# A change to a kernel

A Trainium2 kernel in raw Bass. Each change is traced through the code before it is run; then its result is given, and at the end why.

## The inputs

From the reference program:

~~~python
D_MODEL = 1024
BATCH = 1
SEQ = 1024
DEPTH = 2
DEC_BATCH = 8
DEC_SEQ = 8
PAST_LEN = 8192
PAGE_SIZE = 128
N_EVEN = (DEPTH + 1) // 2
N_ODD = DEPTH // 2
HEAD_DIM = 64
SB_HEADS = 8
SB_WIDTH = SB_HEADS * HEAD_DIM
SB_BLOCK = 128
SSM_WIDTH = D_MODEL // 2
SSM_GROUP = 16
SSM_GROUPS = SSM_WIDTH // SSM_GROUP
SSM_STATE = 64
DIL_PATTERNS = ((128, 1), (512, 4), (2048, 16))
DIL_HEADS = 4
DIL_WIDTH = DIL_HEADS * HEAD_DIM
DIL_BLOCK = 128
ML_HEADS = 4
ML_HEAD_DIM = 128
ML_WIDTH = ML_HEADS * ML_HEAD_DIM
ML_CHUNK = 64
D_FF = 4 * D_MODEL
ROPE_THETA = 10000.0
LN_EPS = 1e-5
DN_ALPHA = (2 * DEPTH) ** 0.25
DN_BETA = (8 * DEPTH) ** -0.25
EVEN_IN = 3 * SB_WIDTH + SSM_WIDTH
EVEN_OUT = SB_WIDTH + SSM_WIDTH
ODD_IN = 3 * len(DIL_PATTERNS) * DIL_WIDTH + 4 * ML_WIDTH + 2 * ML_HEADS
ODD_OUT = DIL_WIDTH + ML_WIDTH
kernel_name = "hybrid_sb_s5_dilated_mlstm_step"
~~~

The reference program's inputs, by name, type and shape:

~~~text
x_prompt: float32 [1, 1024, 1024]
x_sample: float32 [8, 8, 1024]
cache_sb_kv: float32 [1, 640, 128, 2, 8, 64]
state_ssm: float32 [1, 8, 2, 32, 64]
cache_dil0_kv: float32 [1, 8, 128, 2, 4, 64]
cache_dil1_kv: float32 [1, 8, 512, 2, 4, 64]
cache_dil2_kv: float32 [1, 8, 2048, 2, 4, 64]
state_mlstm_c: float32 [1, 8, 4, 128, 128]
state_mlstm_n: float32 [1, 8, 4, 128]
state_mlstm_m: float32 [1, 8, 4]
page_table: int32 [8, 64]
w_in_even: float32 [1, 1024, 2048]
w_out_even: float32 [1, 1024, 1024]
sb_bias: float32 [1, 8]
ssm_lambda_re: float32 [1, 32, 64]
ssm_lambda_im: float32 [1, 32, 64]
ssm_log_dt: float32 [1, 32]
ssm_b_re: float32 [1, 32, 64, 16]
ssm_b_im: float32 [1, 32, 64, 16]
ssm_c_re: float32 [1, 32, 16, 64]
ssm_c_im: float32 [1, 32, 16, 64]
ssm_d: float32 [1, 32, 16]
ssm_w_glu: float32 [1, 512, 512]
w_in_odd: float32 [1, 1024, 4360]
w_out_odd: float32 [1, 768, 1024]
mlstm_b_if: float32 [1, 2, 4]
ln_mix_g: float32 [2, 1024]
ln_mix_b: float32 [2, 1024]
ln_ffn_g: float32 [2, 1024]
ln_ffn_b: float32 [2, 1024]
ffn_w1: float32 [2, 1024, 4096]
ffn_w2: float32 [2, 4096, 1024]
~~~

## The kernel

This version passes the check below. Parts that the changes do not touch are left out, as marked.

~~~python
from contextlib import ExitStack
import numpy as np
import concourse.bass as bass
import concourse.mybir as mybir
F32 = mybir.dt.float32
I32 = mybir.dt.int32
F32R = mybir.dt.float32r
ALU = mybir.AluOpType
ACT = mybir.ActivationFunctionType
AX = mybir.AxisListType
P = 128
SEQ = 1024
DB, DS = 8, 8
NSMP = DB * DS
NT = SEQ + NSMP
D = 1024
KD = D // P
TT = 9
# ... lines 19 to 29 left out
def next_left(nc):
    return (nc._sbuf_addr_for_side("left") + 31) // 32 * 32
class Kernel:
    def __init__(self, nc, io, ctx):
        self.nc, self.io, self.ctx = nc, io, ctx
        self.ident = ctx.enter_context(nc.sbuf_tensor("ident", [P, P], F32))
        self.eps = ctx.enter_context(nc.sbuf_tensor("eps", [P, 1], F32))
        self.sems, self.late = [], []
        self.x = self.xT = None
        self.x_given = [io["x_prompt"][0, t * P:(t + 1) * P, :] for t in range(TT - 1)] + [io["x_sample"].rearrange("b s d -> (b s) d")]
# ... lines 40 to 46 left out
        return self.nc.alloc_sbuf_tensor_at(name, [P, KD, NT], F32R, offset=self.xT_at)
    def sem(self, name):
        self.sems.append(self.nc.alloc_semaphore(name))
        return self.sems[-1]
    def late_sem(self, name, value):
        sem = self.nc.alloc_semaphore(name)
# ... lines 53 to 56 left out
        self.sems = []
        self.nc.all_engine_barrier()
class HighWeights:
    def __init__(self, raw_at, first, second):
        self.raw_at, self.pieces = raw_at, (first, second)
# ... lines 62 to 65 left out
    def __init__(self, K, name, shape, source, side="right", at=None):
        self.K, self.source, self.ctx = K, source, ExitStack()
        if at is None:
            self.w = self.ctx.enter_context(K.nc.sbuf_tensor(name, shape, F32, side=side))
        else:
            self.w = K.nc.alloc_sbuf_tensor_at(name, shape, F32, offset=at)
        self.ready = K.nc.alloc_semaphore(name + "_ld")
    def start(self, sp):
        w = self.w[:, :, :] if len(self.w.shape) == 3 else self.w[:, :].rearrange("p (k n) -> p k n", n=self.source.shape[-1])
        sp.dma_start(w, self.source).then_inc(self.ready, 16)
# ... lines 76 to 79 left out
def load_exp_and_ln(nc):
    nc.scalar.add_instruction(mybir.InstLoadActFuncSet(name=nc.get_next_instruction_name(), act_func_set_id=EXP_AND_LN,
                                                       engine=mybir.EngineType.Activation, ins=[], outs=[]))
class Chain:
    def __init__(self, eng, sem, base=0):
        self.eng, self.sem, self.n, self.base = eng, sem, 0, base
    def __call__(self, ins):
        self.n += 1
        ins.then_inc(self.sem, 1)
        self.eng.wait_ge(self.sem, self.base + self.n)
# ... lines 90 to 93 left out
def turn_and_project(K, T, xH, xL, qT_at, uT_at):
    nc, io = K.nc, K.io
    w_in = io["w_in_even"][0].rearrange("(k p) n -> p k n", p=P)
    RING, PIECES, NB = 4, 4, 6
    PK = KD // PIECES
    with ExitStack() as ctx:
        sb = lambda name, shape, dt=F32: ctx.enter_context(nc.sbuf_tensor("pe_" + name, shape, dt))
        at = lambda name, offset, dt: nc.alloc_sbuf_tensor_at("pe_" + name, [P, KD, HALF], dt, offset=offset)
# ... lines 102 to 108 left out
        banks = [ctx.enter_context(nc.psum_tensor(f"pe_b{i}", [P, 512], F32)) for i in range(NB)]
# ... lines 110 to 278 left out
def stick_prompt(K, T, I, space):
    nc, io = K.nc, K.io
    NB = SEQ // P
# ... lines 282 to 285 left out
        sb = lambda name, shape: ctx.enter_context(nc.sbuf_tensor("sp_" + name, shape, F32))
# ... lines 287 to 292 left out
        loaded, cleared, logits, left, read, summed, weights, turned, out_done, out_copied, kept = (
            K.sem("sp_" + n) for n in ("ld", "clr", "lg", "left", "read", "sum", "w", "trn", "od", "oc", "kept"))
# ... lines 295 to 453 left out
    def __init__(self, K, ctx):
        self.K = K
        sb = lambda name, shape, dt=F32: ctx.enter_context(K.nc.sbuf_tensor("si_" + name, shape, dt, side="right"))
        self.table = sb("table", [1, DB * NPAGES], I32)
        self.bias, self.mask = sb("bias", [P, 1]), sb("mask", [P, 2, 4, NSMP])
        self.hmask, self.sel = sb("hmask", [P, 2, P]), sb("sel", [P, 4, 2 * DS])
        self.table_loaded, self.loaded, self.cleared = K.sem("si_tab"), K.sem("si_ld"), K.sem("si_clr")
        self.kv_loaded = [[K.sem(f"si_kv{i}_{b}") for b in range(2)] for i in range(SLOTS)]
        self.cache = K.io["cache_sb_kv"][0].rearrange("n (p r) c h d -> n p r (c h d)", r=2)
        self.kv = []
# ... lines 464 to 467 left out
        io = self.K.io
        sp.dma_start(self.table[:, :], io["page_table"].rearrange("b n -> (b n)").rearrange("(a n) -> a n", a=1)).then_inc(self.table_loaded, 16)
        for c, b, at, src in row_blocks():
# ... lines 471 to 475 left out
        for c, b, at, src in row_blocks():
# ... lines 477 to 493 left out
    nc, io = K.nc, K.io
    with ExitStack() as ctx:
        sb = lambda name, shape, dt=F32: ctx.enter_context(nc.sbuf_tensor("ss_" + name, shape, dt))
        more = sb("kv", [P, LOOSE, 4, 2 * HW])
        I.kv += [more[:, i] for i in range(LOOSE)]
        kv, kv_loaded, bias, mask, hmask, sel = I.kv, I.kv_loaded, I.bias, I.mask, I.hmask, I.sel
        kT = sb("kT", [P, 2, 4, 2, 2, PAIRS, 2])
        z, l, left = sb("z", [P, 2, 2 * PAGE]), sb("l", [P, 3, 2 * PAGE + 1]), sb("left", [P, 3, 2 * PAGE + 1])
# ... lines 502 to 506 left out
        pair = om[:, 0, :]
# ... lines 508 to 511 left out
        S = {n: K.sem("ss_" + n) for n in (
            "set", "qbd", "zn", "dve", "wn", "wnt", "wntc", "pvn", "newacc", "k_turned", "logits",
            "share", "kept", "summed", "weights", "w_turned", "wT_ready", "pv_done", "om", "sel", "out", "znc", "nkept", "nsh")}
# ... lines 515 to 735 left out
SG, SC, SS = 32, 16, 64
SJ = SG * SS // P
# ... lines 738 to 744 left out
LC = DS
# ... lines 746 to 749 left out
class SpaceInputs:
    def __init__(self, K, ctx):
        self.K = K
        sb = lambda name, shape: ctx.enter_context(K.nc.sbuf_tensor("s5i_" + name, shape, F32, side="right"))
        self.lam, self.ldt, self.ssm_d = sb("lam", [P, 2, SJ]), sb("ldt", [P, SJ]), sb("d", [P, 4])
        self.bn = sb("bn", [P, 2, SJ, SC])
        self.loaded = K.nc.alloc_semaphore("s5i_ld")
    LOADS = 7
    def load(self, sp):
        io, ld = self.K.io, self.loaded
        flat = lambda n: io[n][0].rearrange("g p -> (g p)").rearrange("(j p) -> p j", p=P)
        with self.K.nc.allow_non_contiguous_dma(reason="small"):
# ... lines 762 to 770 left out
    def __init__(self, K, I, ctx):
        self.K, self.I = K, I
        sb = lambda name, shape: ctx.enter_context(K.nc.sbuf_tensor("s5f_" + name, shape, F32))
        self.cf, self.pw = sb("cf", [P, 24, SJ]), sb("pw", [P, 2, LC + 1, SJ])
        self.bb, self.tmpb = sb("bb", [P, 2, SJ, SC]), sb("tmpb", [P, SJ, SC])
        self.E = K.xT[:, 4:8, :].rearrange("p a b -> p (a b)")[:, 0:2 * SJ * NCH].rearrange("p (r j k) -> p r j k", r=2, j=SJ)
        self.m8 = self.cf[:, 3, :]
        self.dt_set, self.lrdt_set, self.mag_set, self.red_set, self.trig_set, self.own = (
            K.sem("s5f_" + n) for n in ("dt", "lrdt", "mag", "red", "trig", "own"))
# ... lines 780 to 783 left out
        (dt, lrdt, mag, m8, den, rden, am1, t0, t1, t2, gr, gi, th, n_, red, ab, sn, cs_) = self.parts()
# ... lines 785 to 789 left out
        a.activation(m8, lrdt, ACT.Exp, scale=float(LC)).then_inc(self.mag_set, 1)
# ... lines 791 to 796 left out
        (dt, lrdt, mag, m8, den, rden, am1, t0, t1, t2, gr, gi, th, n_, red, ab, sn, cs_) = self.parts()
        lr, li, own = self.I.lam[:, 0, :], self.I.lam[:, 1, :], self.own
# ... lines 799 to 891 left out
    nc, io = K.nc, K.io
# ... lines 893 to 895 left out
        sb = lambda name, shape, dt=F32: ctx.enter_context(nc.sbuf_tensor("s5_" + name, shape, dt))
# ... lines 897 to 910 left out
        outs = work[0:2 * DB, 0, 0:SJ * P].rearrange("p (j s) -> p j s", j=SJ)
# ... lines 912 to 914 left out
        W = LC * SJ * SC
# ... lines 916 to 918 left out
        G = [g.rearrange("p (r n) -> p r n", r=2) for g in (work[:, 0, 0:2 * QUARTER * NCH],
                                                            cpad[:, :, :, :].rearrange("p r j c -> p (r j c)"))]
        banks = [ctx.enter_context(nc.psum_tensor(f"s5_b{i}", [P, 512], F32)) for i in range(8)]
        xb, kb, tb = banks[0:4], banks[4:6], banks[6:8]
        y_set = [banks[4:7], banks[0:3]]
        S = {n: K.sem("s5_" + n) for n in ("h0ld", "cld", "padz", "kz", "caz", "own", "wr", "wi",
                                           "cturn", "cS", "hturn", "h0", "wturn", "bT", "kd", "KT", "xd", "xc", "cat", "ca",
                                           "tapped", "rin", "pin", "scan", "pback", "Hset", "Hn", "yd", "yc", "lastr", "fin", "fturn", "osem", "sto")}
# ... lines 927 to 1081 left out
                    v.sem_inc(S["fin"], 1)
# ... lines 1083 to 1189 left out
    nc, io = K.nc, K.io
# ... lines 1191 to 1193 left out
        sb = lambda name, shape: ctx.enter_context(nc.sbuf_tensor("gp_" + name, shape, F32))
        wg, sq, y = T["wg"], sb("sq", [P, 4, NT]), sb("y", [P, 4, NT])
        banks = [ctx.enter_context(nc.psum_tensor(f"gp_b{i}", [P, 512], F32)) for i in range(8)]
        cubic, sig, gelu, done, gates, fin = (K.sem("gp_" + n) for n in ("cub", "sig", "gelu", "done", "gate", "fin"))
# ... lines 1198 to 1252 left out
def project_and_norm(K, tag, weights, kt, residual, gain, bias, high_part, low, ahead, given=None, high_w=None):
    nc, io = K.nc, K.io
    LAG = 2
    with ExitStack() as ctx:
        sb = lambda name, shape: ctx.enter_context(nc.sbuf_tensor(f"{tag}_{name}", shape, F32))
# ... lines 1258 to 1268 left out
        centred, scaled, normed, turned, high, split = (K.sem(f"{tag}_{n}") for n in ("cen", "scl", "nrm", "trn", "high", "low"))
# ... lines 1270 to 1453 left out
def feed_forward(K, tag, layer, xH, xL, first_w1, gain, bias, rows, ahead=None):
    nc, io = K.nc, K.io
    w1d = io["ffn_w1"][layer].rearrange("(k p) n -> p k n", p=P)
    w2d = io["ffn_w2"][layer].rearrange("(c f p) n -> c p f n", f=FC // P, p=P)
    UP, DOWN = KF * 3, 2 * TT
    flat = lambda ap: ap.rearrange("p a b -> p (a b)")
    HSLOTS = 3
    with ExitStack() as ctx:
        sb = lambda name, shape, dt=F32: ctx.enter_context(nc.sbuf_tensor(f"{tag}_{name}", shape, dt))
# ... lines 1463 to 1477 left out
        dn_b = [ctx.enter_context(nc.psum_tensor(f"{tag}_d{i}", [P, 512], F32)) for i in range(4)]
# ... lines 1479 to 1784 left out
WINDOWS = ((128, 1), (512, 4), (2048, 16))
DILH = 4
DW = DILH * HD
# ... lines 1788 to 1794 left out
    r, at = t * P // (SEQ // step), t * P % (SEQ // step)
    return slice(at * step + r, (at + P - 1) * step + r + 1, step)
def dilated_project(K, G, g, weights, ahead):
    nc, io = K.nc, K.io
# ... lines 1799 to 1802 left out
    with ExitStack() as ctx:
        sb = lambda name, shape: ctx.enter_context(nc.sbuf_tensor(tag + name, shape, F32))
# ... lines 1805 to 1812 left out
        v_b = [ctx.enter_context(nc.psum_tensor(f"{tag}ps_v{i}", [P, 512], F32)) for i in range(2)]
# ... lines 1814 to 1950 left out
def dilated_both(K, G, g, weights, ahead):
# ... lines 1952 to 1959 left out
    with ExitStack() as ctx:
        sb = lambda name, shape: ctx.enter_context(nc.sbuf_tensor(tag + name, shape, F32))
        ps = lambda name, shape: ctx.enter_context(nc.psum_tensor(f"{tag}ps_{name}", shape, F32))
# ... lines 1963 to 1997 left out
        with nc.Block() as block:
# ... lines 1999 to 2095 left out
            def _(v):
# ... lines 2097 to 2119 left out
                def scale(u):
# ... lines 2121 to 2231 left out
def last_prompt_and_rows(K, G, weights, next_weights, first_keys):
# ... lines 2233 to 2235 left out
    NTL, ZN = SEQ // P, 3
# ... lines 2237 to 2239 left out
    Mrow, cols, wold = G["Mrow"], G["cols"], G["wold"]
    with ExitStack() as ctx:
        sb = lambda name, shape: ctx.enter_context(nc.sbuf_tensor(tag + name, shape, F32))
        ps = lambda name, shape: ctx.enter_context(nc.psum_tensor(f"{tag}ps_{name}", shape, F32))
        z, pT = sb("z", [P, ZN, DILH, 2 * P]), sb("pT", [P, 2, DILH, 2 * P])
        mask = sb("mask", [P, 2 * P])
# ... lines 2246 to 2248 left out
        banks = [ps(f"r{i}", [P, 512]) for i in range(4)]
        mask_ld, logits, z_ready, m_ready, exps, probs, lse_ready, w_turned, pT_ready, out_done, o_copied, l_turned, l_copied, own, lg = (
# ... lines 2251 to 2256 left out
        wif, bif, selh = row("wif", [P, KD, 32 + MH]), row("bif", [MH, 2]), row("selh", [MH, MH, P])
        reset, x, l, B, g_, d0 = (row(n, [MH, NT]) for n in ("reset", "x", "l", "B", "g", "d0"))
        gs, before, end_m, ends, one, m_out, wo = (row(n, [MH, NSMP]) for n in ("gs", "bf", "em", "ends", "one", "mo", "wo"))
        R = row("R", [P, NT])
        ld, pe_s, dv, ac, st, zeroed = (K.sem("mr_" + n) for n in ("ld", "pe", "dv", "ac", "st", "zero"))
# ... lines 2262 to 2268 stand in the diff
            @block.sync
            def _(sp):
                sp.dma_start(mask[:, :], io["c_bandmask"][1]).then_inc(mask_ld, 16)
# ... lines 2272 to 2288 left out
            def _(pe):
# ... lines 2290 to 2321 left out
                def gates():
                    pe.wait_ge(ld, 96)
                    for n, (n0, nn) in enumerate(N_SLICES):
                        for k in range(KD):
                            mm = pe.matmul(banks[n][0:32 + MH, 0:nn], wif[:, k, :], K.xT[:, k, n0:n0 + nn],
                                           start=(k == 0), stop=(k == KD - 1))
                        mm.then_inc(pe_s, 1)
# ... lines 2329 to 2338 stand in the diff
                    pe.wait_ge(keys_kept, KEYS)
                    for t in range(TT):
                        r = rows_of(t)
                        pe.transpose(banks[t // 4][0:r, (t % 4) * P:(t % 4 + 1) * P], R[:, t * P:t * P + r], K.ident[:, :])
# ... lines 2343 to 2361 left out
            def _(v):
# ... lines 2363 to 2375 left out
                def scale(u):
# ... lines 2377 to 2502 left out
def dilated_combine(K, tag, oT, lse, cT, slices, beside=None):
    nc, io = K.nc, K.io
    ntok = cT.shape[2]
    with ExitStack() as ctx:
# ... lines 2507 to 2514 left out
        if beside:
            mkT, first_keys, w_keys, w_next = beside
            key_b = [ctx.enter_context(nc.psum_tensor(f"{tag}k{i}", [P, 512], F32)) for i in range(2)]
            keys_done, keys_kept, moved = (K.sem(tag + n) for n in ("kd", "kk", "mv"))
        with nc.Block() as block:
# ... lines 2520 to 2589 left out
            def _(pe):
# ... lines 2591 to 2600 left out
                for i, (pair, n0, nn) in enumerate(units):
                    if i >= 2:
                        pe.wait_ge(us, i - 1)
                    for g in range(3):
                        rows = slice(32 * g, 32 * g + DILH)
# ... lines 2606 to 2610 left out
MH, MD = 4, 128
# ... lines 2612 to 2616 left out
def mlstm_project(K, G, first_slab):
    nc, io = K.nc, K.io
    w_in = io["w_in_odd"][0].rearrange("(k p) n -> p k n", p=P)
    mqT, mkT, kn, ve, og = G["mqT"], G["mkT"], G["kn"], G["ve"], G["og"]
# ... lines 2621 to 2638 left out
    NB = 4
    groups = range(3)
    NK = P + NSMP
    NKV = 3 * DB
    per_class = [min(WINDOWS[g][1], DS) for g in groups]
    rows = [io[f"cache_dil{g}_kv"][0].rearrange("b (n r) s h d -> b n r s (h d)", r=WINDOWS[g][1]) for g in groups]
    scratch = [nc.dram_tensor(f"mp_q{g}", (NSMP, DW), F32, kind="Internal").ap() for g in groups]
    scores_at, turn_at, new_at, collect_at = [14, 23, 34], [18, 27, 42], [19, 28, 43], [23, 34, 53]
    value_units = [19, 20, 21, 22, 28, 30, 31, 33, 43, 46, 49, 52]
    SETS = 3
    with ExitStack() as ctx:
        sb = lambda name, shape: ctx.enter_context(nc.sbuf_tensor("mp_" + name, shape, F32))
        slab = [first_slab.w, sb("w1", [P, KD, MSLAB])]
        w_loaded = [first_slab.ready, K.sem("mp_w1l")]
        banks = [ctx.enter_context(nc.psum_tensor(f"mp_b{i}", [P, 512], F32)) for i in range(NB)]
# ... lines 2654 to 2660 stand in the diff
        s_ = sb("s", [P, 2, DB, DS, DILH])
        mask, z = sb("mask", [NSMP, 3, NK]), sb("z", [NSMP, DILH, NK])
        pn, on = sb("pn", [NSMP, DILH, NSMP]), sb("on", [P, 2, NSMP])
        free = 2 * DS * DW * 4
# ... lines 2665 to 2667 left out
        pT = [[pT0[:, 0:4], pT0[:, 4:8]], [pT1[0][:, :, :, :], pT1[1][:, :, :, :]], [pT2[:, 0:4], pT2[:, 4:8]]]
# ... lines 2669 to 2675 left out
        n_b = [s_bank[1 + i][0:NSMP, 0:2 * NSMP].rearrange("p (a k) -> p a k", a=2) for i in range(2)]
# ... lines 2677 to 2680 left out
        q_out, mask_ld, mult, red, pv = (K.sem("mp_" + n) for n in ("qo", "mk", "mu", "red", "pv"))
        k_ld, q_ld = ([K.sem(f"mp_{n}{i}") for i in range(SETS)] for n in ("kl", "ql"))
        v_ld = [K.sem(f"mp_vl{i}") for i in range(2)]
        raw, centred, exps, scaled, logs, lse_set, turned, l_turned, probs, lse_out, new_out, new_kept, fin, dv = (
            K.sem("mp_" + n) for n in ("raw", "cen", "exp", "scl", "log", "lse", "trn", "ltr", "prb", "lo", "no", "nk", "fin", "dv"))
        cleared, rows_ld, zeroed, masked, gathered = (K.sem("mp_" + n) for n in ("clr", "rld", "zero", "msk", "gat"))
        with nc.Block() as block:
            @block.sync
            def _(sp):
# ... lines 2690 to 2707 left out
                for j in range(4):
                    at = slice(QUAD * j, QUAD * (j + 1))
                    sp.dma_start(hm[at, :], io["c_hmask"][0:QUAD, 0:DW]).then_inc(rows_ld, 16)
# ... lines 2711 to 2716 stand in the diff
                p.wait_ge(ones, 1)
                for half in range(2):
                    p.memset(pT[1][half].rearrange("p b c r -> p (b c r)"), 0.0).then_inc(zeroed, 1)
# ... lines 2720 to 2902 left out
            def _(v):
# ... lines 2904 to 2923 left out
                def scale(g):
# ... lines 2925 to 2944 left out
                for w in range(4):
                    for b in range(DB):
# ... lines 2947 to 2953 left out
                        if w >= 1 and b == 3:
                            scale(w - 1)
                        if w >= 1 and b == 4:
                            log_sum(w - 1)
                        if n < NKV:
# ... lines 2959 to 2979 stand in the diff
        cs, ns, sns = (nc.alloc_sbuf_tensor_at(name, shape, F32, offset=kept_at + 4 * at) for name, shape, at in (
            ("mc_cs", [P, MH, P], 0), ("mc_ns", [MH, P], MH * P), ("ms_ns", [DB * MH, P], (MH + 1) * P)))
        rows = lambda name, shape: ctx.enter_context(nc.sbuf_tensor("ms_" + name, shape, F32))
# ... lines 2983 to 3006 stand in the diff
        with nc.Block() as block:
# ... lines 3008 to 3016 stand in the diff
                    sp.dma_start(craw[:, h % 2], io["state_mlstm_c"][0, :, h].rearrange("b v k -> v b k")).then_inc(cl[h % 2], 16)
# ... lines 3018 to 3033 stand in the diff
                running(4)
                running(5)
# ... lines 3036 to 3048 left out
            def _(pe):
                def scores(u):
                    c, h = units[u]
                    t = slice(c * P, (c + 1) * P)
                    if u >= 1:
                        pe.wait_ge(pr, u)
                    pe.matmul(s_b[:, 0, :], mkT[:, h, t], mqT[:, h, t], start=True, stop=True).then_inc(sc, 1)
# ... lines 3056 to 3074 stand in the diff
                        pe.wait_ge(hc, u)
                    pe.transpose(h_b[:, :], hg[:, u % 2, :], K.ident[:, :]).then_inc(ht, 1)
                def sample_scores(h):
# ... lines 3078 to 3083 left out
                    pe.matmul(ss_b[:, 0, :], mkT[:, h, SEQ:NT], mqT[:, h, SEQ:NT], start=True, stop=True)
                    pe.matmul(ss_b[:, 1, :], selh[:, h, 0:NSMP], Mrow[:, SEQ:NT], start=True, stop=True).then_inc(s_sc, 1)
                def state_in(h, q):
                    if q == 1:
# ... lines 3088 to 3093 stand in the diff
                        mm = pe.transpose(t_b[:, b, :], craw[:, h % 2, 4 * q + b, :], K.ident[:, :])
                    mm.then_inc(tin, 1)
                def sample_values(h):
                    pe.wait_ge(cin, 3 * h + 3)
                    pe.wait_ge(pre, h + 1)
                    pe.wait_ge(s_pr, h + 1)
                    for b in range(DB):
                        pe.matmul(sv_b[:, 1, :], qm[:, b, :], sCT[:, h % 2, b, :], start=(b == 0), stop=(b == DB - 1))
                    pe.matmul(sv_b[:, 0, :], spT[:, :], ve[0:NSMP, L, h, :], start=True, stop=True).then_inc(s_nd, 1)
# ... lines 3103 to 3108 stand in the diff
                    if i == 2:
                        pe.wait_ge(ur, 3 * h + 1)
                    for b in range(b0, b1):
                        mm = pe.matmul(su_b[i % 2][:, b - b0, :], kwm[:, b, :], ve[0:NSMP, L, h, :], start=True, stop=True)
# ... lines 3113 to 3116 left out
                def state_out(h, q):
                    if q == 1:
                        pe.wait_ge(co, 2 * h + 1)
                    else:
                        pe.wait_ge(ur, 3 * h + 3)
# ... lines 3122 to 3132 stand in the diff
                        new_states(sample_at(s, 8), 2)
                    if sample_at(s, 0) is not None:
                        sample_scores(sample_at(s, 0))
# ... lines 3136 to 3157 left out
            def _(p):
                def add_mask(c):
                    p.wait_ge(m_ld[c % RING], 16 * (c // RING + 1))
                    p.tensor_tensor(Mall[:, c % RING], Mall[:, c % RING], mask[:, :].unsqueeze(1).to_broadcast([P, MH, P]), ALU.add).then_inc(masked, 1)
# ... lines 3162 to 3167 left out
                def place_keys(h):
                    if h >= 1:
                        p.wait_ge(pd, 3 * h)
                    p.tensor_tensor(wsm[:, :], bmask[:, :], cols[0:NSMP, L, 3, h:h + 1].to_broadcast([NSMP, DB]), ALU.mult).then_inc(wsr, 1)
                    p.wait_ge(wsr, h + 1)
                    p.tensor_tensor(kwm[:, :, :], kn[0:NSMP, L, h * MD:(h + 1) * MD].unsqueeze(1).to_broadcast([NSMP, DB, P]),
                                    wsm[:, :].unsqueeze(2).to_broadcast([NSMP, DB, P]), ALU.mult).then_inc(kr, 1)
# ... lines 3175 to 3182 stand in the diff
                    c, h = units[u]
                    if h == 1 and 2 <= c + 1 < NCK:
                        add_mask(c + 1)
# ... lines 3186 to 3192 left out
            def _(v):
                step = Chain(v, dv)
                v.memset(CT[:, :, :].rearrange("p a b -> p (a b)"), 0.0).then_inc(c0, 1)
                def weights(u):
                    v.wait_ge(ex, u + 1)
                    v.wait_ge(sc, u + 1)
                    if u >= 2:
                        v.wait_ge(nd, u - 1)
                    v.scalar_tensor_tensor(pT[:, u % 2, :], s_b[:, 0, :], MD ** -0.5, e[:, u % 2, :], ALU.mult, ALU.mult).then_inc(pr, 1)
                def outputs(u):
                    c, h = units[u]
# ... lines 3204 to 3214 stand in the diff
                    step(v.reciprocal(f, d))
                    if u >= 2:
                        v.wait_ge(ht, u - 1)
                    v.scalar_tensor_tensor(hg[:, u % 2, :], n[:, 0:MD], f, og[:, c, h * MD:(h + 1) * MD], ALU.mult, ALU.mult).then_inc(hr, 1)
# ... lines 3219 to 3242 left out
                def add_states(h, i):
                    b0, b1 = GROUPS[i]
                    v.wait_ge(pd, 3 * h + i + 1)
                    v.tensor_tensor(sCT[:, h % 2, b0:b1, :], sCT[:, h % 2, b0:b1, :], su_b[i % 2][:, 0:b1 - b0, :], ALU.add).then_inc(ur, 1)
# ... lines 3247 to 3257 stand in the diff
                        keep_sums(sample_at(s, 8))
                    if sample_at(s, 1) is not None:
# ... lines 3260 to 3273 left out
            def _(a):
# ... lines 3275 to 3285 left out
                def keep_sample(h):
                    a.wait_ge(s_ht, h + 1)
                    a.activation(K.xT[:, 2 + h, SEQ:NT], sh_b[:, 0:NSMP], ACT.Copy).then_inc(s_hc, 1)
                def state_out(h, q):
                    if h >= 2 and q == 0:
# ... lines 3291 to 3297 stand in the diff
                        if s >= 2:
                            a.wait_ge(pr, s - 1)
                        a.activation(e[:, s % 2, :], Mall[:, c % RING, h, :], ACT.Exp, bias=cols[:, c, 0, h:h + 1], scale=-1.0).then_inc(ex, 1)
# ... lines 3301 to 3307 stand in the diff
                    if sample_at(s, 8) is not None:
                        keep_sample(sample_at(s, 8))
# ... lines 3310 to 3316 left out
                    if 1 <= s <= NU:
                        u = s - 1
                        c, h = units[u]
# ... lines 3320 to 3326 stand in the diff
                        a.wait_ge(ht, u + 1)
                        a.activation(K.xT[:, 2 + h, c * P:(c + 1) * P], h_b[:, :], ACT.Copy).then_inc(hc, 1)
                a.wait_ge(nin, 2)
                a.activation(sns[:, :], nTo_b, ACT.Copy).then_inc(s_sto, 1)
def program(nc, io):
    with ExitStack() as ctx:
        K = Kernel(nc, io, ctx)
        with ExitStack() as even:
# ... lines 3335 to 3367 left out
            with nc.sbuf_tensor("po0_wh1", [P, 4, D], F32R) as second:
# ... lines 3369 to 3384 left out
        kept, kept_at = ctx.enter_context(ExitStack()), next_left(nc)
        G["Mrow"], G["cols"], G["wold"] = (kept.enter_context(nc.sbuf_tensor(n, shape, F32)) for n, shape in (
            ("Mrow", [MH, NT]), ("cols", [P, TT, 4, MH]), ("wold", [P, MH, NE])))
        G["Mrow_kept"] = nc.dram_tensor("Mrow_kept", (MH, SEQ), F32, kind="Internal").ap()
        with ExitStack() as dil:
# ... lines 3390 to 3400 left out
            outs, sums, rest = G["oT_at"], G["lseT_at"], w2_at + 4 * KD * 2 * DW
# ... lines 3402 to 3411 left out
            right = nc._sbuf_addr_for_side("right")
            G["cT"] = odd.enter_context(nc.sbuf_tensor("cT", [P, 2, NT], F32, side="right"))
# ... lines 3414 to 3426 left out
        with ExitStack() as ml:
# ... lines 3428 to 3431 left out
            G["og_at"] = next_left(nc)
            G["og"] = sb("og", [P, TT, MW])
            mlstm_project(K, G, last_keys)
# ... lines 3435 to 3444 stand in the diff
        high, low = K.high_xT("xH1"), layer.enter_context(nc.sbuf_tensor("xL1", [P, KD, NT], F32R))
        w1 = first_w1(K, 1)
        with ExitStack() as split:
            high_w = HighWeights(po1_at, *(split.enter_context(nc.sbuf_tensor(f"po1_wh{i}", [P, 3, D], F32R)) for i in range(2)))
# ... lines 3449 to 3452 left out
        outs = [io["y_prompt"][0, t * P:(t + 1) * P, :] for t in range(TT - 1)] + [io["y_sample"].rearrange("b s d -> (b s) d")]
        feed_forward(K, "f1", 1, high[:, :, :], low[:, :, :], w1, io["ln_ffn_g"][1], io["ln_ffn_b"][1], outs)
        w1.close()
class FirstChunk(Ahead):
    def __init__(self, K, layer):
        super().__init__(K, f"w1_{layer}", [P, KD * FC], K.io["ffn_w1"][layer].rearrange("(k p) n -> p k n", p=P)[:, :, 0:FC], side="left")
        self.high_at = next_left(K.nc)
        self.high = self.ctx.enter_context(K.nc.sbuf_tensor(f"w1h_{layer}", [P, KD, FC], F32R, side="left"))
        self.low_at = next_left(K.nc)
        self.low = self.ctx.enter_context(K.nc.sbuf_tensor(f"w1l_{layer}", [P, KD, FC], F32R, side="left"))
        self.high_set, self.low_set, self.early = K.sem(f"w1h_{layer}"), K.sem(f"w1l_{layer}"), K.sem(f"w1e_{layer}")
        self.banks = [self.ctx.enter_context(K.nc.psum_tensor(f"up{layer}_{i}", [P, 512], F32)) for i in range(4)]
        self.next_source = K.io["ffn_w1"][layer].rearrange("(k p) n -> p k n", p=P)[:, :, FC:2 * FC]
# ... lines 3466 to 3495 left out
def constants():
# ... lines 3497 to 3517 left out
    own = [j <= i, (j <= i) & ((i - j) % (WINDOWS[2][1] // tile_step(2)) == 0)]
# ... lines 3519 to 3558 left out
~~~

## The check

Each version is built for the chip and then run in the instruction-level simulator with its race detector on. The run must end, and the outputs must be finite and agree with the reference within bounds. A version can fail by a data race, a semaphore race, a deadlock, NaN or inf, wrong values, a read of memory that it has not written, or a refusal by the build. The simulator fills memory that was never written with NaN and refuses most reads of bytes that still belong to an earlier tile.

## Change 1, to the kernel above

~~~diff
--- before.py
+++ after.py
@@ -2262,7 +2262,7 @@
         keys_done, keys_kept, KEYS = K.sem("mk_dn"), K.sem("mk_kp"), 6
         dv_at = {"decayed": DECAYED}
         def key_bank(j):
-            return banks[0 if j in (2, 4) else 3]
+            return banks[0 if j == 4 else 3]
         def chunks(ap, n):
             return (ap[:, 0:SEQ].rearrange("p (c t) -> p c t", t=P), ap[:, SEQ:NT].rearrange("p (c t) -> p c t", t=DS))[n]
         with nc.Block() as block:
@@ -2329,10 +2329,10 @@
                 def keys(j):
                     if j == 0:
                         pe.wait_ge(weights.ready, 16)
-                    if j == 2:
+                    if j == 4:
                         pe.wait_ge(dv, dv_at["decayed"])
                     if j >= 1:
-                        pe.wait_ge(keys_kept, j if j < 2 else j - 1)
+                        pe.wait_ge(keys_kept, j if j < 4 else j - 1)
                     keys_of_third(pe, key_bank(j), weights.w, P * (j // 3), K.xT, j % 3).then_inc(keys_done, 1)
                 def turn_rows():
                     pe.wait_ge(ac, 7)
@@ -2654,7 +2654,9 @@
         s_bank = [ctx.enter_context(nc.psum_tensor(f"mp_s{i}", [P, 512], F32)) for i in range(4)]
         done, copied, ones = K.sem("mp_done"), K.sem("mp_copied"), K.sem("mp_one")
         set_size = 4 * DS * DW
-        kc2, vc = sb("kc", [P, 2, DS * DW]), sb("vc", [P, 2, DS * DW])
+        kc2 = sb("kc", [P, 2, DS * DW])
+        early_rows = G["early_rows"] = EarlyRows(nc, next_left(nc) + 4096)
+        vc = sb("vc", [P, 2, DS * DW])
         kc = [kc2[:, 0, :], kc2[:, 1, :], nc.alloc_sbuf_tensor_at("mp_kc2", [P, DS * DW], F32, offset=G["kn_at"])[:, :]]
         qb = [nc.alloc_sbuf_tensor_at(f"mp_qb{i}", [P, DS * DW], F32, offset=at)[:, :]
               for i, at in enumerate((G["og_at"], G["og_at"] + set_size, G["kn_at"] + set_size))]
@@ -2711,6 +2713,8 @@
                     sp.dma_start(gather[at, DS * j:DS * (j + 1)], io["c_sel"][0:QUAD, 0:DS]).then_inc(rows_ld, 16)
                 for n in range(SETS, NKV):
                     keys(n)
+                sp.wait_ge(pv, len(value_units))
+                early_rows.start(sp, io, G["Mrow_kept"])
             @block.gpsimd
             def _(p):
                 p.memset(ve[:, :, :, MD:MD + 1], 1.0).then_inc(ones, 1)
@@ -2959,21 +2963,49 @@
                             reduce(n)
                 mask_heads(2)
                 finish(2)
+class EarlyRows:
+    RING = 4
+    def __init__(self, nc, at):
+        place = [at]
+        def table(name, shape):
+            t = nc.alloc_sbuf_tensor_at(name, shape, F32, offset=place[0])
+            place[0] += -(-4 * int(np.prod(shape[1:])) // 32) * 32
+            return t
+        self.Mall_at = at
+        self.Mall, self.mask = table("mc_Mall", [P, self.RING, MH, P]), table("mc_mask", [P, P])
+        self.nraw, self.selh = table("ms_nraw", [DB * MH, P]), table("ms_selh", [MH, MH, P])
+        self.smask, self.bmask = table("ms_mask", [NSMP, NSMP]), table("ms_bmask", [NSMP, DB])
+        self.end = place[0]
+        self.ld, self.s_ld = nc.alloc_semaphore("mc_ld"), nc.alloc_semaphore("ms_ld")
+        self.m_ld = [nc.alloc_semaphore(f"mc_m{c}") for c in range(self.RING)]
+    def running(self, sp, c, kept):
+        sp.dma_start(self.Mall[:, c % self.RING], kept[:, c * P:(c + 1) * P].partition_broadcast(P)).then_inc(self.m_ld[c % self.RING], 16)
+    def start(self, sp, io, kept):
+        self.running(sp, 0, kept)
+        sp.dma_start(self.mask[:, :], io["c_mlmask"]).then_inc(self.ld, 16)
+        self.running(sp, 1, kept)
+        sp.dma_start(self.nraw[:, :], io["state_mlstm_n"][0].rearrange("b h k -> (b h) k")).then_inc(self.s_ld, 16)
+        sp.dma_start(self.selh[:, :, :], io["c_selh"]).then_inc(self.s_ld, 16)
+        sp.dma_start(self.smask[:, :], io["c_mlmask_s"]).then_inc(self.s_ld, 16)
+        sp.dma_start(self.bmask[:, :], io["c_bmask"]).then_inc(self.s_ld, 16)
+        self.running(sp, 2, kept)
+        self.running(sp, 3, kept)
 def mlstm_states(K, G, ahead):
     nc, io = K.nc, K.io
     mqT, mkT, kn, ve, og, Mrow, cols, wold = (G[n] for n in ("mqT", "mkT", "kn", "ve", "og", "Mrow", "cols", "wold"))
     units = [(c, h) for c in range(NCK) for h in range(MH)]
     NU = len(units)
-    W, L, RING = MD + 1, TT - 1, 4
+    rows_in = G["early_rows"]
+    W, L, RING = MD + 1, TT - 1, rows_in.RING
     STEPS = NU + 5
     PER = NU // MH
     GROUPS = [(0, 3), (3, 6), (6, 8)]
     def sample_at(s, j):
-        h, off = divmod(s - j, PER)
+        h, off = divmod(s - 1 - j, PER)
         return h if off == 0 and 0 <= h < MH else None
     with ExitStack() as ctx:
         sb = lambda name, shape: ctx.enter_context(nc.sbuf_tensor("mc_" + name, shape, F32))
-        CT, mask, Mall = sb("CT", [P, MH, W]), sb("mask", [P, P]), sb("Mall", [P, RING, MH, P])
+        CT, mask, Mall = sb("CT", [P, MH, W]), rows_in.mask, rows_in.Mall
         e, pT, kw, hg = (sb(n, [P, 2, P]) for n in ("e", "pT", "kw", "hg"))
         nm, den = sb("nm", [P, 2, W]), sb("den", [P, 2, 2])
         kept_at = G["rows_at"] + 4 * 2 * DB * P
@@ -2983,24 +3015,33 @@
         sCT = rows("CT", [P, 2, DB, W])
         craw = nc.alloc_sbuf_tensor_at("ms_craw", [P, 2, DB, P], F32, offset=K.xT_at + 4 * 6 * NT)
         scs = nc.alloc_sbuf_tensor_at("ms_cs", [P, 2, DB, P], F32, offset=G["rows_at"])
-        nraw, nT, nTo = rows("nraw", [DB * MH, P]), rows("nT", [P, DB, MH]), rows("nTo", [P, DB, MH])
-        selh, smask, bmask = rows("selh", [MH, MH, P]), rows("mask", [NSMP, NSMP]), rows("bmask", [NSMP, DB])
+        nraw, nT, nTo = rows_in.nraw, rows("nT", [P, DB, MH]), rows("nTo", [P, DB, MH])
+        selh, smask, bmask = rows_in.selh, rows_in.smask, rows_in.bmask
         qm, kwm, wsm = rows("qm", [P, DB, NSMP]), rows("kwm", [NSMP, DB, P]), rows("wsm", [NSMP, DB])
         se, spT, shg, snm, sden = rows("e", [NSMP, NSMP]), rows("pT", [NSMP, NSMP]), rows("hg", [NSMP, P]), rows("nm", [NSMP, W]), rows("den", [NSMP, 2])
+        dsel, dt, dw = rows("dsel", [P, 2, P]), rows("dt", [P, NSMP]), rows("dw", [P, NSMP])
+        dmx, dex = rows("dmx", [DILH, NSMP]), [rows(f"de{g}", [DILH, NSMP]) for g in range(3)]
+        assert nc._sbuf_addr_for_side("left") <= rows_in.Mall_at and rows_in.end <= G["po1_at"]
         bank = lambda name, shape: ctx.enter_context(nc.psum_tensor(name, shape, F32))
-        s_b, n_b, u_b, h_b = bank("mc_s", [P, MH, P]), bank("mc_n", [P, 2, W]), bank("mc_u", [P, W]), bank("mc_h", [P, P])
+        s_b, h_b = bank("mc_s", [P, MH, P]), bank("mc_h", [P, P])
+        nu_b = [bank(f"mc_nu{i}", [P, 3, W]) for i in range(2)]
         t_b, sn_b = bank("ms_t", [P, 4, P]), bank("ms_sn", [P, 512])
         su_b = [bank(f"ms_u{i}", [P, 3, W]) for i in range(2)]
+        d_b = [b[:, 0, 0:2 * NSMP].rearrange("p (a n) -> p a n", a=2) for b in su_b] + [t_b[:, 0, 0:2 * NSMP].rearrange("p (a n) -> p a n", a=2)]
+        d_ld, d_own, d_cen, d_exp, d_sum, d_log, d_nrm, d_w, d_br, d_done = (
+            K.sem("md_" + n) for n in ("ld", "own", "cen", "exp", "sum", "log", "nrm", "w", "br", "dn"))
         ss_b = sn_b[0:NSMP, 0:2 * NSMP].rearrange("p (a k) -> p a k", a=2)
         sv_b = sn_b[0:NSMP, 2 * NSMP:2 * NSMP + 2 * W].rearrange("p (a k) -> p a k", a=2)
         sh_b = sn_b[:, 2 * NSMP + 2 * W:3 * NSMP + 2 * W]
         nTo_b = sn_b[0:DB * MH, 2 * NSMP:2 * NSMP + P]
-        ld, sc, ex, er, pr, nd, hr, ht, hc, kwr, ud, cu, dv, fin, c_done, c0 = (
-            K.sem("mc_" + n) for n in ("ld", "sc", "ex", "er", "pr", "nd", "hr", "ht", "hc", "kw", "ud", "cu", "dv", "fin", "cd", "c0"))
+        ld, s_ld, m_ld = rows_in.ld, rows_in.s_ld, rows_in.m_ld
+        K.sems += [ld, s_ld, *m_ld]
+        sc, ex, er, pr, nd, hr, ht, hc, kwr, ud, cu, dv, fin, c_done, c0 = (
+            K.sem("mc_" + n) for n in ("sc", "ex", "er", "pr", "nd", "hr", "ht", "hc", "kw", "ud", "cu", "dv", "fin", "cd", "c0"))
         sto = K.late_sem("mc_sto", 48)
-        n_scaled, masked, dil_kept, m_ld = K.sem("mc_nsc"), K.sem("mc_masked"), K.sem("mc_dk"), [K.sem(f"mc_m{c}") for c in range(RING)]
-        s_ld, tin, cin, s_sc, ms_, s_ex, s_pr, s_nd, ur, s_hr, s_ht, s_hc, pre, to, co, s_sto, nin, kr, pd = (
-            K.sem("ms_" + n) for n in ("ld", "tin", "cin", "sc", "ms", "ex", "pr", "nd", "ur", "hr", "ht", "hc", "pre",
+        n_scaled, masked, dil_kept = K.sem("mc_nsc"), K.sem("mc_masked"), K.sem("mc_dk")
+        tin, cin, s_sc, ms_, s_ex, s_pr, s_nd, ur, s_hr, s_ht, s_hc, pre, to, co, s_sto, nin, kr, pd = (
+            K.sem("ms_" + n) for n in ("tin", "cin", "sc", "ms", "ex", "pr", "nd", "ur", "hr", "ht", "hc", "pre",
                                        "to", "co", "sto", "nin", "kr", "pd"))
         qz, wsr, nTr, nk, nTd = (K.sem("ms_" + n) for n in ("qz", "wsr", "nTr", "nk", "nTd"))
         cl, st = [K.sem("ms_cl0"), K.sem("ms_cl1")], [K.late_sem(f"ms_st{i}", 32) for i in range(2)]
@@ -3008,9 +3049,8 @@
             @block.sync
             def _(sp):
                 def running(c):
-                    if c >= RING:
-                        sp.wait_ge(ex, MH * (c - RING + 1))
-                    sp.dma_start(Mall[:, c % RING], G["Mrow_kept"][:, c * P:(c + 1) * P].partition_broadcast(P)).then_inc(m_ld[c % RING], 16)
+                    sp.wait_ge(ex, MH * (c - RING + 1))
+                    rows_in.running(sp, c, G["Mrow_kept"])
                 def state(h):
                     if h >= 2:
                         sp.wait_ge(tin, 2 * (h - 1))
@@ -3018,16 +3058,9 @@
                 def keep(h):
                     sp.wait_ge(co, 2 * (h + 1))
                     sp.dma_start(io["mlstm_c_sample"][0, :, h].rearrange("b v k -> v b k"), scs[:, h % 2]).then_inc(st[h % 2], 16)
-                sp.dma_start(mask[:, :], io["c_mlmask"]).then_inc(ld, 16)
-                running(0)
-                sp.dma_start(nraw[:, :], io["state_mlstm_n"][0].rearrange("b h k -> (b h) k")).then_inc(s_ld, 16)
-                sp.dma_start(selh[:, :, :], io["c_selh"]).then_inc(s_ld, 16)
-                sp.dma_start(smask[:, :], io["c_mlmask_s"]).then_inc(s_ld, 16)
-                sp.dma_start(bmask[:, :], io["c_bmask"]).then_inc(s_ld, 16)
-                running(1)
+                for g in range(3):
+                    sp.dma_start(dsel[32 * g:32 * g + DILH, :, :], io["c_selpair"]).then_inc(d_ld, 16)
                 state(0)
-                running(2)
-                running(3)
                 state(1)
                 sp.wait_ge(dil_kept, 1)
                 ahead.start(sp)
@@ -3056,19 +3089,19 @@
                 def values(u):
                     c, h = units[u]
                     t = slice(c * P, (c + 1) * P)
-                    if u >= 1:
-                        pe.wait_ge(er, u)
-                    else:
+                    if u >= 2:
+                        pe.wait_ge(er, u - 1)
+                        pe.wait_ge(cu, u - 1)
+                    if u == 0:
                         pe.wait_ge(c0, 1)
                     if u >= MH:
                         pe.wait_ge(cu, u - MH + 1)
-                    pe.matmul(n_b[:, 1, :], mqT[:, h, t], CT[:, h, :], start=True, stop=True)
+                    b = nu_b[u % 2]
+                    pe.matmul(b[:, 1, :], mqT[:, h, t], CT[:, h, :], start=True, stop=True)
+                    pe.wait_ge(kwr, u + 1)
+                    pe.matmul(b[:, 2, :], kw[:, u % 2, :], ve[:, c, h, :], start=True, stop=True).then_inc(ud, 1)
                     pe.wait_ge(pr, u + 1)
-                    pe.matmul(n_b[:, 0, :], pT[:, u % 2, :], ve[:, c, h, :], start=True, stop=True).then_inc(nd, 1)
-                    pe.wait_ge(kwr, u + 1)
-                    if u >= 1:
-                        pe.wait_ge(cu, u)
-                    pe.matmul(u_b[:, :], kw[:, u % 2, :], ve[:, c, h, :], start=True, stop=True).then_inc(ud, 1)
+                    pe.matmul(b[:, 0, :], pT[:, u % 2, :], ve[:, c, h, :], start=True, stop=True).then_inc(nd, 1)
                 def turn(u):
                     pe.wait_ge(hr, u + 1)
                     if u >= 1:
@@ -3088,6 +3121,8 @@
                         pe.wait_ge(cin, 3 * h + 1)
                     else:
                         pe.wait_ge(cl[h % 2], 16 * (h // 2 + 1))
+                        if h == 0:
+                            pe.wait_ge(d_done, 1)
                         if h >= 1:
                             pe.wait_ge(co, 2 * h)
                     for b in range(4):
@@ -3103,6 +3138,7 @@
                 def new_states(h, i):
                     b0, b1 = GROUPS[i]
                     if i == 0:
+                        pe.wait_ge(d_done, 1)
                         pe.wait_ge(kr, h + 1)
                         if h >= 1:
                             pe.wait_ge(ur, 3 * h)
@@ -3122,11 +3158,21 @@
                     for b in range(4):
                         mm = pe.transpose(t_b[:, b, :], sCT[:, h % 2, 4 * q + b, 0:MD], K.ident[:, :])
                     mm.then_inc(to, 1)
+                def spread_dilated():
+                    pe.wait_ge(d_ld, 48)
+                    pe.wait_ge(d_w, 3)
+                    for pair in range(2):
+                        for g in range(3):
+                            at = slice(32 * g, 32 * g + DILH)
+                            mm = pe.matmul(d_b[g][:, pair, :], dsel[at, pair, :], dw[at, :], start=True, stop=True)
+                    mm.then_inc(d_br, 1)
                 for s in range(STEPS):
                     if s < NU:
                         scores(s)
                     if 1 <= s <= NU:
                         values(s - 1)
+                    if s == 2:
+                        spread_dilated()
                     if 3 <= s < NU + 3:
                         turn(s - 3)
                     if sample_at(s, 8) is not None:
@@ -3175,8 +3221,9 @@
                 p.memset(qm[:, :, :].rearrange("p a b -> p (a b)"), 0.0).then_inc(qz, 1)
                 p.wait_ge(ld, 16)
                 add_mask(0)
+                add_mask(1)
+                p.wait_ge(d_done, 1)
                 p.tensor_copy(K.xT[:, 0:2, :], G["cT"][:, :, :]).then_inc(dil_kept, 1)
-                add_mask(1)
                 p.wait_ge(qz, 1)
                 p.wait_ge(s_ld, 64)
                 for u in range(2, NU):
@@ -3204,11 +3251,11 @@
                     n = nm[:, u % 2, :]
                     v.wait_ge(nd, u + 1)
                     v.wait_ge(n_scaled, u + 1)
-                    v.tensor_tensor(n, n, n_b[:, 0, :], ALU.add).then_inc(er, 1)
+                    v.tensor_tensor(n, n, nu_b[u % 2][:, 0, :], ALU.add).then_inc(er, 1)
                     v.wait_ge(er, u + 1)
                     v.wait_ge(ud, u + 1)
                     v.wait_ge(c0, 1)
-                    v.scalar_tensor_tensor(CT[:, h, :], CT[:, h, :], wold[:, h, c:c + 1], u_b[:, :], ALU.mult, ALU.add).then_inc(cu, 1)
+                    v.scalar_tensor_tensor(CT[:, h, :], CT[:, h, :], wold[:, h, c:c + 1], nu_b[u % 2][:, 2, :], ALU.mult, ALU.add).then_inc(cu, 1)
                     d, f = den[:, u % 2, 0:1], den[:, u % 2, 1:2]
                     step(v.scalar_tensor_tensor(d, n[:, MD:W], -1.0, n[:, MD:W], ALU.mult, ALU.max))
                     step(v.tensor_tensor(d, d, cols[:, c, 2, h:h + 1], ALU.max))
@@ -3247,11 +3294,38 @@
                 def keep_sums(h):
                     v.wait_ge(ur, 3 * h + 3)
                     v.tensor_copy(nTo[:, :, h:h + 1], sCT[:, h % 2, :, MD:W]).then_inc(nk, 1)
+                own = Chain(v, d_own)
+                lses, outs, cs_ = G["lseTs"], G["oTs"], G["cT"][:, :, SEQ:NT]
+                def centre_dilated():
+                    own(v.tensor_tensor(dmx[:, :], lses[0][:, :], lses[1][:, :], ALU.max))
+                    own(v.tensor_tensor(dmx[:, :], dmx[:, :], lses[2][:, :], ALU.max))
+                    for g in range(3):
+                        v.tensor_tensor(lses[g][:, :], lses[g][:, :], dmx[:, :], ALU.subtract).then_inc(d_cen, 1)
+                def add_dilated():
+                    v.wait_ge(d_exp, 3)
+                    own(v.tensor_tensor(dmx[:, :], dex[0][:, :], dex[1][:, :], ALU.add))
+                    v.tensor_tensor(dmx[:, :], dmx[:, :], dex[2][:, :], ALU.add).then_inc(d_sum, 1)
+                def normalise_dilated():
+                    v.wait_ge(d_log, 1)
+                    for g in range(3):
+                        v.tensor_tensor(lses[g][:, :], lses[g][:, :], dmx[:, :], ALU.subtract).then_inc(d_nrm, 1)
+                def combine_dilated():
+                    v.wait_ge(d_br, 1)
+                    for pair in range(2):
+                        own(v.tensor_tensor(cs_[:, pair, :], outs[0][:, pair, :], d_b[0][:, pair, :], ALU.mult))
+                        for g in (1, 2):
+                            own(v.tensor_tensor(dt[:, :], outs[g][:, pair, :], d_b[g][:, pair, :], ALU.mult))
+                            own(v.tensor_tensor(cs_[:, pair, :], cs_[:, pair, :], dt[:, :], ALU.add))
+                    v.sem_inc(d_done, 1)
+                beside = {0: add_dilated, 1: normalise_dilated, 3: combine_dilated}
+                centre_dilated()
                 for s in range(STEPS):
                     if 2 <= s < NU + 2:
                         outputs(s - 2)
                     if s < NU:
                         weights(s)
+                    if s in beside:
+                        beside[s]()
                     if sample_at(s, 8) is not None:
                         add_states(sample_at(s, 8), 1)
                         add_states(sample_at(s, 8), 2)
@@ -3291,7 +3365,18 @@
                         a.wait_ge(st[h % 2], 16 * (h // 2))
                     a.wait_ge(to, 2 * h + q + 1)
                     a.activation(scs[:, h % 2, 4 * q:4 * q + 4, :], t_b[:, :, :], ACT.Copy).then_inc(co, 1)
+                load_exp_and_ln(nc)
+                for g in range(3):
+                    a.wait_ge(d_cen, g + 1)
+                    a.activation(dex[g][:, :], G["lseTs"][g][:, :], ACT.Exp).then_inc(d_exp, 1)
                 for s in range(STEPS):
+                    if s == 1:
+                        a.wait_ge(d_sum, 1)
+                        a.activation(dmx[:, :], dmx[:, :], ACT.Ln).then_inc(d_log, 1)
+                    if s == 2:
+                        for g in range(3):
+                            a.wait_ge(d_nrm, g + 1)
+                            a.activation(dw[32 * g:32 * g + DILH, :], G["lseTs"][g][:, :], ACT.Exp).then_inc(d_w, 1)
                     if s < NU:
                         c, h = units[s]
                         a.wait_ge(masked, c + 1)
@@ -3301,7 +3386,7 @@
                         if s >= 2:
                             a.wait_ge(ud, s - 1)
                         a.activation(kw[:, s % 2, :], kn[:, c, h * MD:(h + 1) * MD], ACT.Copy, scale=cols[:, c, 3, h:h + 1]).then_inc(kwr, 1)
-                    if s == 0:
+                    if s == 1:
                         a.wait_ge(nin, 1)
                         a.activation(nT[:, :, :].rearrange("p b h -> p (b h)"), sh_b[:, 0:DB * MH], ACT.Copy).then_inc(nTr, 1)
                         a.wait_ge(nTr, 1)
@@ -3320,7 +3405,7 @@
                         a.wait_ge(nd, u + 1)
                         if u >= 2:
                             a.wait_ge(hr, u - 1)
-                        a.activation(nm[:, u % 2, :], n_b[:, 1, :], ACT.Copy, scale=cols[:, c, 1, h:h + 1]).then_inc(n_scaled, 1)
+                        a.activation(nm[:, u % 2, :], nu_b[u % 2][:, 1, :], ACT.Copy, scale=cols[:, c, 1, h:h + 1]).then_inc(n_scaled, 1)
                     if 3 <= s < NU + 3:
                         u = s - 3
                         c, h = units[u]
@@ -3435,10 +3520,9 @@
             last_keys.close()
             weights.close()
             K.next_stage()
-            dilated_combine(K, "dd_", G["oTs"], G["lseTs"], G["cT"][:, :, SEQ:NT], [(0, NSMP)])
             po1_at = (right - 4 * 6 * D) // 32 * 32
             weights = Ahead(K, "po1_w", [P, 6, D], io["w_out_odd"][0].rearrange("(k p) n -> p k n", p=P), at=po1_at)
-            G["rows_at"] = right
+            G["rows_at"], G["po1_at"] = right, po1_at
             mlstm_states(K, G, weights)
         kept.close()
         K.next_stage()
~~~

### Trace

1. Inventory, in diff order.
 - `key_bank(j)`: key block 2 moves from `banks[0]` to `banks[3]`; the `decayed` wait moves from j=2 to j=4; the `keys_kept` threshold changes.
 - `mlstm_project`: `EarlyRows` is placed at `next_left(nc) + 4096`, between `kc2` and `vc`. SP waits `pv` and then issues its loads.
 - Class `EarlyRows`: `Mall`, `mask`, `nraw`, `selh`, `smask`, `bmask`, and semaphores `ld`, `s_ld`, `m_ld`.
 - `mlstm_states`: samples are one step later; new `dsel, dt, dw, dmx, dex`; `nu_b` (2 banks) replaces `n_b, u_b`; `d_b` lies in `su_b` and `t_b`; the `md_` semaphores are new.
 - PE: `values` is reordered, `spread_dilated` is added, and there are `d_done` waits. Pool gains a `d_done` wait. DVE and ACT take over the small combine.
 - Program: `dilated_combine("dd_")` is removed and `po1_at` is exported.

2. Key banks. j=0,1,2,3,5 use bank 3; j=4 uses bank 0. j=1,2,3 wait `keys_kept` 1,2,3, so each waits for its predecessor to be copied. j=4 waits 3 and `decayed`; bank 0 held no earlier key block. j=5 waits 4, and block 3, the last in bank 3, is the fourth kept. `gates` writes banks 0 to 2 if `N_SLICES` has three entries, so bank 3 gains no new owner. j=4 keeps the guard that bank 0 needed at j=2. Closed by `j if j < 4 else j - 1`.

3. What do the early loads overwrite? With DW=256 and DS=8, `vc` is 2·2048·4 = 16384 bytes from A. The table starts at A+4096: 8192 + 512 + 512 + 2048 + 256 + 32 = 11552, ending at A+15648. It lies wholly inside `vc`, so `s_`, `z` and `mask` are untouched. The guard is `sp.wait_ge(pv, len(value_units))`, i.e. 12. The lines that increment `pv` are left out; the list has 12 units and the semaphore bears their name, so 12 fits the last consumption but is not proved. The new users of the address are the tables only.

4. Are the semaphores safe over the stage change? They come from `nc.alloc_semaphore`, and join `K.sems` only in `mlstm_states`, so the clear before that stage cannot strike them. `Ahead.ready` is made the same way. Counts: `s_ld` gets 4·16=64 and Pool waits 64; `ld` gets 16; `m_ld[c]` gets 16 each for c=0..3. `running(4)` waits `ex` 4, which lies after `masked` 1 and so after Pool's wait for the first load. No two increments of one `m_ld` are in flight. `Mrow_kept` is filled a stage earlier, tied to a `K.sem` of that stage.

5. Space in `mlstm_states`. Printed left-side tensors: CT 2080, e/pT/kw/hg 4096, nm 1056, den 32; sCT 8256, nT and nTo 256, qm 2048, kwm 4096, wsm 32, se/spT/shg/snm/sden 1600; new ones 1024+256+256+256+768 = 2560. The sum is 26112. The table sits at og's end plus `w1` (32·MSLAB), `kc` 16384 and 4096. MSLAB is left out; 256 would give 28672 before other items. An explicit assert tests both ends, so an overlap would be a build error, not silent; the total cannot be formed fully.

6. PSUM. Banks: s, h, nu0, nu1, t, sn, u0, u1 = 8. `[P,3,129]` fp32 is 1548 bytes, the shape `su_b` already has. For `values(u)`, the bank was last read by unit u-2: ACT reads slice 1, DVE slices 0 and 2. `er >= u-1` and `cu >= u-1` cover DVE, and `er` is after `n_scaled`, which covers ACT. Can ACT read while PE writes the same bank? ACT waits `nd u+1`, now on the last of the three matmuls; the Trainium skill says matmuls complete in program order. DVE reads slice 0 after `n_scaled`, so it does not meet ACT there. Every matmul is a complete start/stop group, so a bit clear harms no sum.

7. Hazards around CT and kw. `values(4)` waits `cu` 1, the update of head 0. DVE updates CT after `er`, hence after `nd`, so slice 1 has been computed. `kw[s%2]` waits `ud >= s-1`, the matmul of unit s-2. `pT` waits `nd >= u-1`. For u=31: `er` 30, `cu` 30, `cu` 28 are all reachable.

8. Small combine, data. DVE: max, max, then three subtractions. ACT: Exp into `dex`. DVE writes the sums into `dmx` only after `d_exp` 3. ACT Ln follows `d_sum`, DVE subtracts after `d_log`, and ACT writes `dw` at partitions 0, 32, 64. Exp and Ln share the set loaded by `load_exp_and_ln`. PE reads only the four written rows per group. The three row tiles write `su_b[0]`, `su_b[1]`, `t_b`: different banks, as the skill's PSUM page demands for different row tiles. DVE multiplies with one PSUM input each, chained by `own`, and `d_done` follows the last chained wait.

9. Does the combine deadlock? Step 0: DVE `weights(0)` then `add_dilated`, needing ACT's prelude. ACT step 1 waits `d_sum`, supplied at DVE step 0. DVE step 1 waits `ex` 2, then `d_log`, both from ACT step 1. ACT step 2 gets `d_nrm`. PE step 2 issues `values(1)` and the spread. DVE step 3 first runs `outputs(1)` and `weights(3)`, needing `sc` 4 and `ex` 4, and only then combines. So PE must not meet a `d_done` wait before `scores(3)`. `state_in(0,0)` has that wait; its place in the step loop is left out. With `s - 1 - j`, a place at j=2 falls at step 3, after `scores(3)`; j=0 or 1 would lock. The one-step shift is what moves j=2 past the danger. Only `sample_scores` is printed at j=0. No printed line closes a cycle.

10. Pool waits `d_done` after masks 0 and 1. Steps 0 to 3 are units of chunk 0, needing `masked` 1 only. Mask 2 is added later, for step 8. No printed early step depends on Pool's later work.

11. Does the last sample still fit? STEPS is 37, so s ends at 36. For h=3, s = 25+j, allowing j up to 11; earlier 12 fitted. The largest printed j is 8, at s=33. State stores come after it in lines left out; they fit unless one is at j=12. ACT's `nin` wait moves to step 1 along with `sample_scores(0)`, so that pair keeps its relation.

12. Do `oTs`, `lseTs` and `cT` survive? `cT` lies just below `right`, inside the `po1_w` range. Its load waits `dil_kept`, which Pool raises after `d_done` and the copy. `scs` at `right` is written after `to`, behind `state_in`'s `d_done`. `craw` occupies xT rows 6 and 7, which the projections read until their end, so it is no home for `oTs`. Their addresses are left out; before `d_done` no printed write of this stage but the combine's own meets them.

13. Weighing. The riskiest new access is the early table load over `vc`, closed by the `pv` wait and the 11552-byte extent. The next are the `d_done` wait in `state_in` and the loop end, where deciding lines are unseen. No printed line yields a fault, so the forecast is a pass, with deadlock the main alternative.

Verdict before the run: it passes the check (chance of passing: 75 in 100).

### Result

The version passed the check. It also gave the right result on a Trainium2 chip.

## Why change 1 passed

A near version failed with a data race:

~~~text
PsumBankConflict: PSUM bank conflict (core 0): PE WRITE(ms_u0) and the earlier PE WRITE(ms_u0) both use PSUM bank 6, partitions 0-31, and nothing orders them: the earlier instruction is PE instruction #15417 and engine PE is only synchronized with PE instructions through #15409. PSUM collision: two Tensor Engine matmuls from different row tiles (stationary operands at SBUF partitions 0 and 32, tiling mode 32x128) write the same PSUM bank quadrant (partitions 0-127 and 0-127) without ordering. The PE array runs different row tiles of one tiling mode concurrently; on trn2 this is NRT error 1004 (PSUM_COLLISION) at 4 or more fp32 columns per matmul and silently wrong sums at 1-2 columns.
[cut]
~~~

From that version to this one (the hunks that bear on the fault; one other is left out):

~~~diff
--- before.py
+++ after.py
@@ -3028,5 +3028,5 @@
         t_b, sn_b = bank("ms_t", [P, 4, P]), bank("ms_sn", [P, 512])
         su_b = [bank(f"ms_u{i}", [P, 3, W]) for i in range(2)]
-        d_b = su_b[0][:, :, :].rearrange("p a w -> p (a w)")[:, 0:6 * NSMP].rearrange("p (a g n) -> p a g n", a=2, g=3)
+        d_b = [b[:, 0, 0:2 * NSMP].rearrange("p (a n) -> p a n", a=2) for b in su_b] + [t_b[:, 0, 0:2 * NSMP].rearrange("p (a n) -> p a n", a=2)]
         d_ld, d_own, d_cen, d_exp, d_sum, d_log, d_nrm, d_w, d_br, d_done = (
             K.sem("md_" + n) for n in ("ld", "own", "cen", "exp", "sum", "log", "nrm", "w", "br", "dn"))
@@ -3122,4 +3122,6 @@
                     else:
                         pe.wait_ge(cl[h % 2], 16 * (h // 2 + 1))
+                        if h == 0:
+                            pe.wait_ge(d_done, 1)
                         if h >= 1:
                             pe.wait_ge(co, 2 * h)
@@ -3163,5 +3165,5 @@
                         for g in range(3):
                             at = slice(32 * g, 32 * g + DILH)
-                            mm = pe.matmul(d_b[:, pair, g, :], dsel[at, pair, :], dw[at, :], start=True, stop=True)
+                            mm = pe.matmul(d_b[g][:, pair, :], dsel[at, pair, :], dw[at, :], start=True, stop=True)
                     mm.then_inc(d_br, 1)
                 for s in range(STEPS):
@@ -3311,10 +3313,10 @@
                     v.wait_ge(d_br, 1)
                     for pair in range(2):
-                        own(v.tensor_tensor(cs_[:, pair, :], outs[0][:, pair, :], d_b[:, pair, 0, :], ALU.mult))
+                        own(v.tensor_tensor(cs_[:, pair, :], outs[0][:, pair, :], d_b[0][:, pair, :], ALU.mult))
                         for g in (1, 2):
-                            own(v.tensor_tensor(dt[:, :], outs[g][:, pair, :], d_b[:, pair, g, :], ALU.mult))
+                            own(v.tensor_tensor(dt[:, :], outs[g][:, pair, :], d_b[g][:, pair, :], ALU.mult))
                             own(v.tensor_tensor(cs_[:, pair, :], cs_[:, pair, :], dt[:, :], ALU.add))
                     v.sem_inc(d_done, 1)
-                beside = {0: add_dilated, 1: normalise_dilated, 4: combine_dilated}
+                beside = {0: add_dilated, 1: normalise_dilated, 3: combine_dilated}
                 centre_dilated()
                 for s in range(STEPS):
~~~

The easiest place to break was `spread_dilated`. Its `dsel` and `dw` operands start at partitions 0, 32 and 64, so its matmuls run in different row tiles, and each writes all 128 output partitions. The skill's PSUM page and the message give the same rule: different row tiles of one tiling mode may not write one bank quadrant unordered, and the array runs them concurrently.

The near version put all three groups into `su_b[0]` through `d_b[:, pair, g, :]`, 6·64 = 384 fp32 columns of one bank. The message reports two PE writes to `ms_u0` in bank 6, with stationary operands at partitions 0 and 32. The pair is likely a g=0 and a g=1 matmul. Disjoint columns do not help.

Here `d_b` takes one bank per group: `su_b[0]`, `su_b[1]` and `t_b`. Writes that share a bank then come from one row tile only.

Borrowing `t_b` creates a new risk, because `state_in(0, 0)` transposes into it. `if h == 0: pe.wait_ge(d_done, 1)` holds that back until the DVE has read the products, and `new_states` has the same wait for `su_b`. `d_done` is raised after the last `own(...)` wait. The simulator and a chip run both passed.

The trace in hindsight. The forecast was right. Step 8 decided it: it noted the row tiles at partitions 0, 32 and 64 and their three separate banks, which is the fault of the near version. Step 13 nevertheless named the `vc` overlay as the riskiest access and left the row tiles out. The recounts hold: 11552 bytes of tables, 26112 bytes of printed tensors, eight banks, 12 value units. Steps 2, 3, 4, 5, 9, 11 and 12 rested partly on left-out lines, among them the entries of `N_SLICES`, the `pv` increments, the filling of `Mrow_kept`, MSLAB, the place of `state_in` in the loop, the late state stores and the addresses of `oTs` and `lseTs`. The pass settles the builder's space assert, the absence of a deadlock on the `d_done` waits, and the loop end for this program. It shows no reported race on the borrowed addresses.

To carry over. When small matmuls of one tiling mode whose operands start at partitions 0, 32 and 64 are packed into the same PSUM quadrants with nothing ordering them, check that each row tile has its own bank, since disjoint columns are not enough. For any bank borrowed for this, check that its next writer waits for the last reader.
